# A change to a kernel

A Trainium2 kernel in Tile for eight cores. Each change is traced through the code before it is run; then its result is given, and at the end why.

## The inputs

From the reference program:

~~~python
D_MODEL = 1024
BATCH = 1
SEQ = 512
DEPTH = 1
HEAD_DIM = 64
N_HEADS_SB = 8
N_HEADS_FOX = 8
D_SB = N_HEADS_SB * HEAD_DIM
D_FOX = N_HEADS_FOX * HEAD_DIM
D_MIX = D_SB + D_FOX
D_IN = 3 * D_SB + 3 * D_FOX + N_HEADS_FOX
D_FF = 2816
D_PLE = 256
BLOCK_Q = 128
EPS = 1e-6
FFN_RES_WEIGHT = 0.5
FORGET_BIAS_INIT = 3.0
kernel_name = "hybrid_stickbreak_fox_macaron_block"
_drawn_inputs = setup_float32
def setup_float32(seed: int = 0) -> dict:
    key = jax.random.key(0)
    ks = iter(jax.random.split(key, 32))
    def dense(shape, fan_in):
        return jax.random.normal(next(ks), (DEPTH,) + shape, jnp.float32) * (fan_in ** -0.5)
    def gain(dim):
        return 1.0 + 0.02 * jax.random.normal(next(ks), (DEPTH, dim), jnp.float32)
    inp = {}
    inp["x"] = jax.random.normal(next(ks), (BATCH, SEQ, D_MODEL), jnp.float32)
    inp["p"] = jax.random.normal(next(ks), (DEPTH, BATCH, SEQ, D_PLE), jnp.float32)
    inp["ffn1_pre_g"] = gain(D_MODEL)
    inp["ffn1_w_gate"] = dense((D_MODEL, D_FF), D_MODEL)
    inp["ffn1_w_up"] = dense((D_MODEL, D_FF), D_MODEL)
    inp["ffn1_w_down"] = dense((D_FF, D_MODEL), D_FF)
    inp["ffn1_post_g"] = gain(D_MODEL)
    inp["mix_pre_g"] = gain(D_MODEL)
    inp["w_in"] = dense((D_MODEL, D_IN), D_MODEL)
    inp["b_forget"] = FORGET_BIAS_INIT + 0.5 * jax.random.normal(next(ks), (DEPTH, N_HEADS_FOX), jnp.float32)
    inp["sb_group_g"] = gain(D_SB)
    inp["fox_group_g"] = gain(D_FOX)
    inp["w_out"] = dense((D_MIX, D_MODEL), D_MIX)
    inp["mix_post_g"] = gain(D_MODEL)
    inp["ffn2_pre_g"] = gain(D_MODEL)
    inp["ffn2_w_gate"] = dense((D_MODEL, D_FF), D_MODEL)
    inp["ffn2_w_up"] = dense((D_MODEL, D_FF), D_MODEL)
    inp["ffn2_w_down"] = dense((D_FF, D_MODEL), D_FF)
    inp["ffn2_post_g"] = gain(D_MODEL)
    inp["ple_pre_g"] = gain(D_MODEL)
    inp["w_ple_gate"] = dense((D_MODEL, D_MODEL), D_MODEL)
    inp["w_ple_proj"] = dense((D_PLE, D_MODEL), D_PLE)
    inp["ple_post_g"] = gain(D_MODEL)
    return inp
def setup_float32(seed=0):
    import zlib
    import numpy as np
    out = dict(_drawn_inputs(seed))
    spreads = {}
    factors = {'ffn1_pre_g': 3.938,
     'ffn1_post_g': 5.565,
     'mix_pre_g': 3.333,
     'sb_group_g': 23.919,
     'fox_group_g': 24.442,
     'mix_post_g': 12.32,
     'ffn2_pre_g': 24.019,
     'ffn2_post_g': 37.685,
     'ple_pre_g': 33.9,
     'ple_post_g': 24.111}
    for name, (base, spread) in spreads.items():
        noise = np.random.default_rng([zlib.crc32(name.encode()), seed]).standard_normal(out[name].shape)
        drawn = base * np.exp(spread * noise) if base else spread * noise
        out[name] = __import__('jax').numpy.asarray(drawn.astype(out[name].dtype))
    for name, factor in factors.items():
        out[name] = (out[name] * factor).astype(out[name].dtype)
    return out
def setup_inputs():
    return {k: jnp.asarray(v).astype(jnp.bfloat16) for k, v in setup_float32(0).items()}
~~~

## The kernel

This version passes the check below. Parts that the changes do not touch are left out, as marked.

~~~python
import concourse.bass as bass
from concourse import mybir
from concourse.libnrt import PhysicalAddress, get_dma_mask_from_physical, logical_to_physical_core_id
AF = mybir.ActivationFunctionType
ALU = mybir.AluOpType
BF = mybir.dt.bfloat16
F16 = mybir.dt.float16
F32 = mybir.dt.float32
EPS = 1e-6
ACT_SCALE = 2.0 ** -6
NEG = -1.0e30
AGC = {1: ((0, 1), (1, 3), (3, 5), (5, 8)), 2: ((0, 1), (1, 4), (4, 8))}
RSC = ((0, 2), (2, 5), (5, 7), (7, 8))
LN_SET = "natural_log_exp_and_others"
def input_shard_spec():
    a = ("core_a", "core_b", "hbm")
    g = ("core_b", "hbm")
    spec = {
        "x": (None, "core_a", None),
        "p": (None, None, a, None),
        "b_forget": (None, a),
    }
    for n in ("ffn1", "ffn2"):
        spec[n + "_w_gate"] = (None, None, g)
        spec[n + "_w_up"] = (None, None, g)
        spec[n + "_w_down"] = (None, g, None)
    return spec
class Kernel:
    def __init__(self, tc, ins, outs, pool, pp):
        self.tc, self.nc, self.ins, self.out = tc, tc.nc, ins, outs[0]
        self.pool, self.pp = pool, pp
        self.n = 0
    def sb(self, shape, dt, name, tag=None):
        return self.pool.tile(shape, dt, name=name, tag=tag or name)
    def after(self, later, earlier):
        self.tc.add_manual_dep(
            later.ins,
            earlier.ins.name,
            mybir.DependencyInfo(mybir.DependencyClass.Sync, mybir.DependencyReason.DATA),
            reason="load order",
        )
    def mm(self, out, lhsT, rhs, start, stop, share=False):
        return self.nc.tensor.matmul(out, lhsT, rhs, start=start, stop=stop, skip_group_check=share)
    def buffers(self):
        sb = self.sb
        self.B = [self.pp.tile([128, 512], F32, name=f"bank{i}") for i in range(8)]
        self.rs = {}
        self.ag = {}
        for n in (1, 2):
            self.rs[n] = [sb([128, 4, b - a, 64], F16, f"rsin{n}_{a}") for a, b in RSC]
        self.ag[1] = [sb([128, b - a, 8, 64], F16, f"agin1_{a}") for a, b in AGC[1]]
        self.ag[2] = [sb([128, 4, b - a, 64], F16, f"agin2_{a}") for a, b in AGC[2]]
        self.oin = sb([128, 8, 64], F16, "oin")
        self.fin = [sb([128, 8, 256], BF, f"fin{i}") for i in range(2)]
    def shared(self):
        t = self.rs[1] + self.ag[1] + [self.oin] + self.ag[2] + self.rs[2] + self.fin
        return [x[:] for x in t]
    def consts(self):
        nc, sb = self.nc, self.sb
        g = nc.gpsimd
        self.identb = sb([128, 128], BF, "identb")
        self.ident = sb([128, 128], F16, "ident")
        self.onesb = sb([128, 128], BF, "onesb")
        self.blkb = sb([128, 128], BF, "blkb")
        self.eps = sb([128, 1], F32, "eps")
        self.epss = sb([128, 1], F32, "epss")
        self.un = sb([128, 128], F16, "un")
        self.negones = sb([128, 128], F16, "negones")
        self.masksb = sb([128, 128], BF, "masksb")
        self.maskfx = sb([128, 128], BF, "maskfx")
        self.tri = sb([128, 512], F16, "tri")
        self.one32 = sb([1, 1], F32, "one32")
        nc.vector.memset(self.one32[:], 1.0)
        v = nc.vector
        v.memset(self.eps[:], EPS)
        v.memset(self.epss[:], EPS * ACT_SCALE * ACT_SCALE)
        self.wrm = sb([128, 512], BF, "wrm")
        self.twosb = sb([128, 128], BF, "twosb")
        self.ones32 = sb([128, 128], F32, "ones32")
        v.memset(self.onesb[:], 1.0)
        v.memset(self.wrm[:], 0.0)
        v.memset(self.ident[:], 1.0)
        v.memset(self.twosb[:], 2.0)
        v.memset(self.ones32[:], 1.0)
        def sel(t, base, mult, step, op, fill, n=128):
            g.affine_select(out=t, in_=t, pattern=[[step, n]], compare_op=op, fill=fill, base=base, channel_multiplier=mult)
        sel(self.ident[:], 0, 1, -1, ALU.is_equal, 0.0)
        v.tensor_copy(self.identb[:], self.ident[:])
    def consts_late(self):
        nc = self.nc
        g, v = nc.gpsimd, nc.vector
        def sel(t, base, mult, step, op, fill, n=128):
            g.affine_select(out=t, in_=t, pattern=[[step, n]], compare_op=op, fill=fill, base=base, channel_multiplier=mult)
        g.memset(self.un[:], -1.0)
        sel(self.un[:], 0, 1, -1, ALU.is_ge, 0.0)
        g.memset(self.negones[:], -1.0)
        g.memset(self.masksb[:], 0.0)
        sel(self.masksb[:], 0, -1, 1, ALU.is_gt, NEG)
        g.memset(self.maskfx[:], 0.0)
        sel(self.maskfx[:], 0, 1, -1, ALU.is_ge, NEG)
        g.memset(self.tri[:], 1.0)
        sel(self.tri[:], 0, -1, 1, ALU.is_ge, 0.0, 512)
        g.memset(self.blkb[:], 0.0)
        g.memset(self.blkb[0:64, 0:64], 1.0)
        g.memset(self.blkb[64:128, 64:128], 1.0)
    def load_first(self):
        nc, sb, ins = self.nc, self.sb, self.ins
        x = ins["x"]
        self.x = [sb([128, 1024], BF, f"x{i}", f"early{i}") for i in range(2)]
        self.gpre = sb([8, 128], BF, "gpre")
        self.wg, self.wu, self.wd = {}, {}, {}
        for c in (slice(0, 512), slice(512, 1024)):
            nc.sync.dma_start(out=self.x[0][:, c], in_=x[0, 0:128, c])
        nc.sync.dma_start(out=self.x[1][:], in_=x[0, 128:256, :])
        nc.sync.dma_start(out=self.gpre[:], in_=ins["ffn1_pre_g"][0, :].rearrange("(k p) -> k p", p=128))
        self.alloc_ffn(1)
        for j in range(4):
            self.load_gu(1, j)
    def alloc_ffn(self, n):
        self.wg[n] = [self.sb([128, 2, 704], BF, f"wg{n}_{j}", f"wg{j}") for j in range(4)]
        self.wu[n] = [self.sb([128, 2, 704], BF, f"wu{n}_{j}", f"wu{j}") for j in range(4)]
        self.wd[n] = self.sb([128, 6, 1024], BF, f"wd{n}", "wd")
    def load_gu(self, n, j, gate=True, up=True):
        r = slice(j * 256, (j + 1) * 256)
        for name, w, on in (("gate", self.wg, gate), ("up", self.wu, up)):
            if on:
                src = self.ins[f"ffn{n}_w_{name}"][0, r, :].rearrange("(k p) f -> p k f", p=128)
                self.nc.sync.dma_start(out=w[n][j][:], in_=src)
    def load_down(self, n, gate=None):
        nc = self.nc
        w = self.ins[f"ffn{n}_w_down"]
        def tiles(k, m):
            return nc.sync.dma_start(out=self.wd[n][:, k:m, :], in_=w[0, k * 128:m * 128, :].rearrange("(k p) f -> p k f", p=128))
        d = tiles(0, 3)
        if gate is not None:
            self.after(d, gate)
        for h in range(2):
            nc.sync.dma_start(out=self.wd[n][h * 64:h * 64 + 64, 5, :], in_=w[0, 640:704, :])
        tiles(3, 5)
    def load_small(self):
        nc, sb, ins = self.nc, self.sb, self.ins
        names = ["ffn1_post_g", "mix_pre_g", "mix_post_g", "ffn2_pre_g", "ffn2_post_g", "ple_pre_g"]
        self.gv = sb([56, 128], BF, "gv")
        for i, n in enumerate(names):
            nc.gpsimd.dma_start(out=self.gv[i * 8:(i + 1) * 8, :], in_=ins[n][0, :].rearrange("(k p) -> k p", p=128))
        nc.gpsimd.dma_start(out=self.gv[48:56, 0:64], in_=ins["sb_group_g"][0, :].rearrange("(k p) -> k p", p=64))
        nc.gpsimd.dma_start(out=self.gv[48:56, 64:128], in_=ins["fox_group_g"][0, :].rearrange("(k p) -> k p", p=64))
        self.bfg = sb([128, 1], BF, "bfg")
        nc.gpsimd.dma_start(out=self.bfg[:], in_=ins["b_forget"][0:1, 0:1].to_broadcast([128, 1]))
    def load_own(self):
        nc, sb = self.nc, self.sb
        self.xo = sb([64, 1024], BF, "xo")
        self.pid = nc.sync.partition_id()
        nc.sync.dma_start(out=self.xo[:], in_=self.ins["x"][0, bass.ds((self.pid % 4) * 64, 64), :])
    def load_win(self, part, gate=None):
        nc, sb, ins = self.nc, self.sb, self.ins
        w = ins["w_in"]
        if part == 0:
            self.wq = sb([128, 8, 385], BF, "wq")
        for s, b in list(enumerate((0, 3, 1, 4, 2, 5)))[part * 4:part * 4 + 4]:
            d = nc.sync.dma_start(
                out=self.wq[:, :, s * 64:(s + 1) * 64],
                in_=w[0, :, bass.ds(self.pid * 64 + b * 512, 64)].rearrange("(k p) f -> p k f", p=128),
            )
            if gate is not None:
                self.after(d, gate)
                gate = None
        if part == 1:
            nc.sync.dma_start(out=self.wq[:, :, 384:385], in_=w[0, :, bass.ds(self.pid + 3072, 1)].rearrange("(k p) f -> p k f", p=128))
    def load_wout(self, gate):
        nc = self.nc
        self.wo = self.sb([128, 8, 1024], BF, "wo")
        w = self.ins["w_out"]
        for h in range(2):
            for s in range(0, 8, 4):
                r = slice(h * 512 + s * 64, h * 512 + (s + 4) * 64)
                d = nc.sync.dma_start(
                    out=self.wo[h * 64:(h + 1) * 64, s:s + 4, :], in_=w[0, r, :].rearrange("(s p) n -> p s n", p=64)
                )
                if h == 0 and s == 0:
                    self.after(d, gate)
    def load_ple(self):
        nc, sb, ins = self.nc, self.sb, self.ins
        self.wpp = sb([128, 2, 1024], BF, "wpp")
        nc.sync.dma_start(out=self.wpp[:], in_=ins["w_ple_proj"][0].rearrange("(k p) f -> p k f", p=128))
        self.gpo = sb([128, 512], BF, "gpo")
        for h in range(2):
            nc.sync.dma_start(
                out=self.gpo[h * 64:(h + 1) * 64, :],
                in_=ins["ple_post_g"][0:1, h * 512:(h + 1) * 512].to_broadcast([64, 512]),
            )
    def load_pleg(self, ks, gate=None):
        nc, sb, ins = self.nc, self.sb, self.ins
        for k in ks:
            t = sb([128, 1024], BF, f"wpg{k}", f"early{k}")
            self.wpg.append(t)
            d = nc.sync.dma_start(out=t[:], in_=ins["w_ple_gate"][0, k * 128:(k + 1) * 128, :])
            if gate is not None:
                self.after(d, gate)
                gate = None
    def rstd(self, out, ss, scale, eps):
        nc = self.nc
        self.n += 1
        t = self.sb([128, ss.shape[1]], F32, f"ln{self.n}")
        nc.scalar.activation(t[:], ss, AF.Ln, bias=eps[:, 0:1], scale=scale)
        nc.scalar.activation(out, t[:], AF.Exp, scale=-0.5)
        return t
    def warm(self, n, bank, cols=512):
        for _ in range(n):
            self.mm(self.B[bank][:, 0:cols], self.onesb[:], self.wrm[:, 0:cols], True, True)
    def prenorm_x(self):
        self.hT = self.sb([128, 8, 256], F16, "hT")
        self.gp = self.sb([128, 8], F32, "gp")
        self.rb = self.sb([128, 256], F32, "rb")
        self.xst = {}
    def stat_x(self, i):
        nc = self.nc
        a = self.sb([128, 1], F32, f"ssa{i}")
        b = self.sb([128, 1], F32, f"ssb{i}")
        j = self.sb([128, 1024], BF, f"junk{i}", f"junk{i % 2}")
        nc.scalar.activation(j[:, 0:512], self.x[i][:, 0:512], AF.Square, accum_out=a[:])
        nc.vector.tensor_tensor_reduce(
            out=j[:, 512:1024], in0=self.x[i][:, 512:1024], in1=self.x[i][:, 512:1024], scale=1.0 / 1024, scalar=EPS,
            op0=ALU.mult, op1=ALU.add, accum_out=b[:],
        )
        self.xst[i] = (a, b)
    def rstd_x(self, bank):
        nc = self.nc
        t = [self.sb([128, 1], F32, f"lnx{i}") for i in range(2)]
        r = [self.sb([128, 1], F32, f"rx{i}") for i in range(2)]
        dg = self.sb([128, 256], F32, "dgx")
        for i in range(2):
            a, b = self.xst[i]
            nc.scalar.activation(t[i][:], a[:], AF.Ln, bias=b[:, 0:1], scale=1.0 / 1024)
        for i in range(2):
            nc.scalar.activation(r[i][:], t[i][:], AF.Exp, scale=-0.5)
        for i in range(2):
            nc.vector.tensor_scalar_mul(dg[:, i * 128:i * 128 + 128], self.ident[:], r[i][:])
        self.dgx, self.rbank = dg, self.B[bank][:, 0:256]
    def spread_x(self):
        self.mm(self.rbank, self.ones32[:], self.dgx[:], True, True)
        self.nc.scalar.copy(self.rb[:], self.rbank)
    XB = (6, 7, 5, 4)
    def trans_x(self, i):
        for k in range(8):
            c = k % 2 * 256 + i * 128
            self.mm(self.B[self.XB[k // 2]][:, c:c + 128], self.x[i][:, k * 128:(k + 1) * 128], self.identb[:], True, True)
    def evac_x(self, k):
        nc, st, c = self.nc, self.B[self.XB[k // 2]], k % 2 * 256
        if k // 2 % 2 == 0:
            nc.scalar.activation(self.hT[:, k, :], st[:, c:c + 256], AF.Copy, scale=self.gp[:, k:k + 1])
        else:
            nc.vector.tensor_scalar_mul(self.hT[:, k, :], st[:, c:c + 256], self.gp[:, k:k + 1])
    def gu(self, n, ks, rhs, ms=range(6), parts=(0, 1)):
        w = (self.wg[n], self.wu[n])
        for k in ks:
            for m in ms:
                b, j, kk = self.B[m], k // 2, k % 2
                for i in parts:
                    if m < 5:
                        self.ffn = self.mm(
                            b[:, i * 256:i * 256 + 256], w[i][j][:, kk, m * 128:m * 128 + 128], rhs(k), k == 0 and i == 0, k == 7, share=True
                        )
                    else:
                        self.mm(b[i * 64:i * 64 + 64, 0:256], w[i][j][:, kk, 640:704], rhs(k), k == 0, k == 7, share=True)
    def silu(self, n, m):
        nc, b = self.nc, self.B[m]
        s = self.sb([128, 256], F16, f"silu{n}_{m}", f"silu{m}")
        p = slice(0, 128) if m < 5 else slice(64, 128)
        gate, up = (b[:, 0:256], b[:, 256:512]) if m < 5 else (b[0:64, 0:256], b[64:128, 0:256])
        if n == 1:
            gs = self.sb([128, 256], F16, f"gs{m}", f"gs{m % 2}")
            q = slice(0, gate.shape[0])
            nc.vector.tensor_mul(gs[q, :], gate, self.rb[q, :])
            gate = gs[q, :]
        nc.scalar.activation(s[p, :], gate, AF.Silu)
        if n == 1:
            z = self.sb([128, 256], F16, f"zs{m}", f"zs{m % 2}")
            (nc.vector if m == 4 else nc.gpsimd).tensor_mul(z[p, :], s[p, :], self.rb[p, :])
            s = z
        return lambda: self.glu(n, m, p, up, s)
    def glu(self, n, m, p, up, s):
        nc = self.nc
        nc.vector.scalar_tensor_tensor(out=self.act[n][m][p, :], in0=up, scalar=ACT_SCALE, in1=s[p, :], op0=ALU.mult, op1=ALU.mult)
        if m == 5:
            nc.vector.tensor_copy(self.act[n][m][0:64, :], self.act[n][m][64:128, :])
    DB = (6, 7, 5, 0, 1, 2, 3, 4)
    def down(self, n, cc, sem0, mid, head):
        nc, B = self.nc, self.B
        nd, nm = head
        def step(d, ms):
            for m in ms:
                p = slice(0, 128) if m < 5 else slice(64, 128) if d % 2 else slice(0, 64)
                self.mm(
                    B[self.DB[d]][:, 0:256], self.wd[n][p, m, d * 128:(d + 1) * 128], self.act[n][m][p, :], m == (0 if d < nd else 5), m == 4
                )
        for d in range(nd):
            step(d, range(nm))
        for d in range(8):
            step(d, range(5, 6))
        sd, c, jobs = None, 0, []
        for d in range(8):
            step(d, range(nm if d < nd else 0, 5))
            a, b = RSC[c]
            if d == a:
                sd = self.sb([128, 4, b - a, 64], F16, f"rsout{n}_{c}", f"rsout{c}")
            src, dst = B[self.DB[d]][:, 0:256].rearrange("p (s t) -> p s t", s=4), sd[:, :, d - a, :]
            if d % 2 == 1:
                self.sent = nc.scalar.copy(dst, src)
            else:
                nc.vector.tensor_copy(dst, src)
            if d == b - 1:
                jobs.append((self.rs[n][c], lambda q, t=sd: t[:, q], cc.sems[sem0 + c]))
                c += 1
                if c == 1:
                    self.exchange(cc, jobs)
                    jobs = []
            if d == 4:
                mid()
        self.exchange(cc, jobs)
    def exchange(self, cc, jobs):
        for arm in self.tc.SwitchCoreId([mybir.EngineType.Pool], n=512):
            rank = arm.logical % 8
            base, me = arm.logical - rank % 4, rank % 4
            phys = [logical_to_physical_core_id(base + q, arm.node_id_4, trn_type="TRN2") for q in range(4)]
# ... lines 326 to 328 left out
            for tile, src, sem in jobs:
# ... lines 330 to 332 left out
                if every[me]:
                    cc.remote_dma_fused([bass.RemoteDMATransfer(dma_engine_mask=every[me], pieces=t)])
                else:
                    for q in range(4):
                        cc.remote_dma_fused([bass.RemoteDMATransfer(dma_engine_mask=mask[me][q], pieces=t[q:q + 1])])
            for tile, src, sem in jobs:
                cc.wait_inc(sem, sum(bin(every[q] or mask[q][me]).count("1") for q in range(4)), acquire=[tile[:]])
    def chain_begin(self, tag, sf, st, gpost, gpp, gsq, xy):
        sb = self.sb
        ch = dict(
            tag=tag, sf=sf, st=st, gpost=gpost, gpp=gpp, gsq=gsq, xy=xy,
            u=sb([128, 8, 64], F16, f"u{tag}"),
            sq=sb([128, 8, 64], BF, f"sq{tag}"),
            xu=sb([128, 8, 64], BF, f"xu{tag}"),
        )
        if gpp is not None:
            ch["ug"] = sb([128, 8, 64], F16, f"ug{tag}")
        return ch
    def scaled(self, out, f, g, k0, k1):
        n = k1 - k0
        k = slice(k0, k1)
        self.nc.vector.tensor_mul(out[:, k, :], f.rearrange("p (k t) -> p k t", k=n), g[:, k].unsqueeze(2).to_broadcast([128, n, 64]))
    def scaled_act(self, out, bank, g, k0, k1):
        for k in range(k0, k1):
            o = (k - k0) * 64
            self.nc.scalar.activation(out[:, k, :], bank[:, o:o + 64], AF.Copy, scale=g[:, k:k + 1])
    def chain_chunk(self, ch, f, k0, k1, late=False):
        nc = self.nc
        k = slice(k0, k1)
        fk = f.rearrange("p (k t) -> p k t", k=k1 - k0)
        if not late:
            nc.scalar.activation(ch["sq"][:, k, :], fk, AF.Square)
        if ch["gpp"] is None:
            self.scaled(ch["u"], f, ch["gpost"], k0, k1)
        nc.vector.tensor_mul(ch["xu"][:, k, :], fk, ch["xy"][:, k, :])
        if ch["gpp"] is not None:
            self.scaled(ch["ug"], f, ch["gpp"], k0, k1)
        if late:
            return lambda: nc.scalar.activation(ch["sq"][:, k, :], fk, AF.Square)
    def sums_f(self, ch, k0, k1):
        for kk in range(k0, k1):
            self.mm(ch["sf"][:, 0:64], self.onesb[:], ch["sq"][:, kk, :], kk == 0, kk == 7)
    def sums_s(self, ch, k0, k1):
        st = ch["st"]
        for kk in range(k0, k1):
            self.mm(st[:, 64:128], ch["gsq"][:, kk:kk + 1].to_broadcast([128, 128]), ch["sq"][:, kk, :], kk == 0, kk == 7, share=True)
        for kk in range(k0, k1):
            self.mm(st[:, 128:192], self.twosb[:], ch["xu"][:, kk, :], False, kk == 7, share=True)
    def chain_end(self, ch, eps, xg, s0, send, early=None):
        nc, sb, tag, st = self.nc, self.sb, ch["tag"], ch["st"]
        v = nc.vector
# ... lines 384 to 386 left out
        nc.scalar.activation(rr[:], ln[:], AF.Exp, scale=-1.0)
        if early is not None:
            early()
        q = [sb([128, 64], F32, f"q{tag}{i}") for i in range(4)]
        w = sb([128, 8, 64], F16, f"w{tag}")
        def wr(a, b):
            v.tensor_mul(w[:, a:b, :], ch["ug"][:, a:b, :], r[:].unsqueeze(1).to_broadcast([128, b - a, 64]))
        pieces = AGC[int(tag[1] != "1") + 1]
        m = pieces[-1][0]
        def add(a, b):
            v.tensor_add(w[:, a:b, :], w[:, a:b, :], xg[:, a:b, :])
# ... lines 398 to 408 left out
        for i, (a, b) in enumerate(pieces):
# ... lines 410 to 412 left out
            send(i, h[:, a:b, :])
        return r, q[3]
    def chain_x(self, ch, r, x):
        nc, sb, tag = self.nc, self.sb, ch["tag"]
        v = nc.vector
        t = sb([128, 8, 64], F16, f"t{tag}")
        xn = sb([128, 8, 64], F32, f"x{tag}")
        v.tensor_mul(t[:], ch["u"][:], r[:].unsqueeze(1).to_broadcast([128, 8, 64]))
        v.tensor_add(xn[:], t[:], x[:])
        return xn
    def times(self, name, x, g, scale=1.0):
        t = self.sb([128, 8, 64], F16, name)
        self.nc.vector.scalar_tensor_tensor(
            out=t[:], in0=x[:], scalar=scale, in1=g.unsqueeze(2).to_broadcast([128, 8, 64]), op0=ALU.mult, op1=ALU.mult
        )
        return t
    def scale_pleg(self, g, ks):
        self.wpgs = [t[:].bitcast(F16) for t in self.wpg]
        for k in ks:
            self.nc.vector.tensor_scalar_mul(self.wpgs[k], self.wpg[k][:], g[:, k:k + 1])
    def gate_mm(self, out, src, ks):
        for k in ks:
            for h in range(2):
                self.mm(
                    out[h * 64:(h + 1) * 64, :], src[:, k, :], self.wpgs[k][:, h * 512:(h + 1) * 512], k == 0, k == 7, share=True
                )
    def back(self, src, dst):
        for k in range(8):
            h = k // 4
            self.mm(dst[h * 64:(h + 1) * 64, (k % 4) * 128:(k % 4 + 1) * 128], src[:, k, :], self.ident[:], True, True)
    def reduce_rs(self, n, c, bank):
        a, b = RSC[c]
        w = (b - a) * 64
        for R in range(4):
            i = self.mm(self.B[bank][:, 0:w], self.ident[:], self.rs[n][c][:, R, :, :], R == 0, R == 3)
            if R == 0:
                self.reduced = i
        return self.B[bank][:, 0:w]
    def gather(self, cc, i, src, sem):
        k = cc.remote_dma_broadcast_einops(self.ag[1][i][:], src, remote_sem=cc.sems[sem], repeat="R p k t -> S p k R t")
        cc.wait_inc(cc.sems[sem], k, acquire=[self.ag[1][i][:]])
    def hk(self, n, k):
        for i, (a, b) in enumerate(AGC[n]):
            if a <= k < b:
                if n == 2:
                    return self.ag[2][i][:, :, k - a, :]
                return self.ag[n][i][:, k - a, :, :].rearrange("p r t -> p (r t)")
    def qkv(self, scale):
        nc, B, sb = self.nc, self.B, self.sb
        def qk(k):
            h = self.hk(1, k)
            self.mm(B[0][:], self.wq[:, k, 0:128], h, k == 0, k == 7)
            self.mm(B[1][:], self.wq[:, k, 128:256], h, k == 0, k == 7)
        def vf(k):
            h = self.hk(1, k)
            for i in range(4):
                bank, o = B[2 + i // 2], (i % 2) * 129
                first = k == 0 and i % 2 == 0
                self.mm(bank[:, o:o + 129], h[:, i * 128:(i + 1) * 128], self.wq[:, k, 256:385], first, k == 7, share=True)
# ... lines 472 to 487 left out
        def zqk(j):
            self.mm(z[j], k[0:64, j * 128:(j + 1) * 128], q[0:64, j * 128:512], j != 3, False, share=True)
        def lqk(i):
            self.mm(L[i], q[64:128, i * 128:(i + 1) * 128], k[64:128, 0:(i + 1) * 128], i != 0, False, share=True)
        def lmask(i):
            self.mm(L[i][:, i * 128:(i + 1) * 128], self.identb[:], self.maskfx[:], False, True, share=True)
        def zmask(j):
            self.mm(z[j][:, 0:128], self.identb[:], self.masksb[:], False, False, share=True)
# ... lines 496 to 525 left out
    def attention(self, gate):
        nc, B, sb = self.nc, self.B, self.sb
# ... lines 528 to 530 left out
        for j in (3, 2, 1, 0):
            for jj in range(3, j, -1):
                self.mm(z[j][:, (jj - j) * 128:], self.negones[:], sp[jj][:], False, False, share=True)
            self.mm(z[j], self.un[:], sp[j][:], False, True, share=True)
        nl, nm, P, ssum = [None] * 4, [None] * 4, [None] * 4, [None] * 4
        for i in (3, 2, 1, 0):
            w = (i + 1) * 128
# ... lines 538 to 541 left out
            )
        dg = {}
        a = [sb([128, 512 - j * 128], F16, f"a{j}") for j in range(4)]
        def aexp(j):
            nc.scalar.activation(a[j][:], z[j], AF.Exp)
# ... lines 547 to 553 left out
        T = [B[0][:, 0:128], *L[1:]]
        osb, ofx = (B[1][0:64, 0:256], B[5][0:64, 0:256]), (B[6][64:128, 0:256], B[7][64:128, 0:256])
        so = sb([128, 8, 64], F16, "so")
        PT = sb([128, 4, 512], F16, "PT")
        def norm(i):
            rc = sb([128, 1], F32, f"rc{i}")
            dg[i] = sb([128, 128], F16, f"dg{i}")
            nc.vector.reciprocal(rc[:], ssum[i][:])
            nc.vector.tensor_scalar_mul(dg[i][:], self.ident[:], rc[:])
            for j in range(i + 1):
                self.mm(T[i][:, j * 128:(j + 1) * 128], P[i][:, j * 128:(j + 1) * 128], dg[i][:], True, True)
        def back(i, eng):
            src = T[i].rearrange("p (j c) -> p j c", c=128)
            dst = PT[:, 0:i + 1, i * 128:(i + 1) * 128]
            if eng is nc.scalar:
                nc.scalar.copy(dst, src)
            else:
                nc.vector.tensor_copy(dst, src)
        def pv(i):
            for j in range(i + 1):
                self.mm(ofx[i // 2][:, i % 2 * 128:i % 2 * 128 + 128], v[:, j, 64:128], PT[:, j, i * 128:(i + 1) * 128], j == 0, j == i)
        gate(range(0, 4))
        norm(3)
        gate(range(4, 5))
        norm(2)
        back(3, nc.vector)
        gate(range(5, 6))
        norm(1)
        pv(3)
        back(2, nc.vector)
        def av(j, n):
            lo = max(j * 128, n * 256)
            self.mm(osb[n][:, lo - n * 256:256], v[:, j, 0:64], a[j][:, lo - j * 128:(n + 1) * 256 - j * 128], j == n * 2 + 1, j == 0, share=True)
        av(3, 1)
        av(2, 1)
# ... lines 589 to 597 left out
        for n in (1, 0):
            nc.scalar.copy(so[0:64, n * 4:n * 4 + 4].rearrange("p s t -> p (s t)"), osb[n])
        pv(1)
        pv(0)
        self.sent = nc.vector.tensor_copy(so[64:128, 0:4].rearrange("p s t -> p (s t)"), ofx[0])
        gate(range(6, 8))
        self.warm(5, 0)
        return so
    def group_norm(self):
        nc, B, sb = self.nc, self.B, self.sb
# ... lines 608 to 618 left out
        for h in range(2):
            k = slice(h * 4, h * 4 + 4)
            nc.vector.tensor_mul(mg[:, k, :], w[:, k, :], r[:].unsqueeze(1).to_broadcast([128, 4, 64]))
        self.mg = mg
    def mix_out(self, c, bank):
        m = self.B[bank][:, 0:128]
        for dd in range(2):
            d = c * 2 + dd
            for s in range(8):
                self.mm(
                    m[:, dd * 64:dd * 64 + 64], self.wo[:, s, d * 128:(d + 1) * 128], self.mg[:, s, :],
                    s == 0 and dd == 0, s == 7, share=True,
                )
        return m
    def run(self, cc):
        nc, B, sb = self.nc, self.B, self.sb
        A, V = nc.scalar, nc.vector
        self.act = {n: [sb([128, 256], F16, f"act{n}_{m}", f"act{m}") for m in range(6)] for n in (1, 2)}
        self.load_first()
        nc.scalar.preload_act_table_set(LN_SET)
        self.consts()
        self.load_small()
        self.prenorm_x()
        self.load_own()
        self.load_down(1)
        self.load_win(0)
        self.wpg = []
        self.warm(3, 0)
        self.warm(1, 0, 256)
        self.trans_x(0)
        self.stat_x(0)
        self.warm(1, 0, 384)
        self.mm(B[1][:, 0:8], self.gpre[:], self.identb[0:8, 0:8], True, True)
        V.tensor_copy(self.gp[:], B[1][:, 0:8])
        self.trans_x(1)
        self.warm(1, 0, 256)
        for k in (0, 2, 1, 3, 4, 6, 5, 7):
            self.evac_x(k)
        self.stat_x(1)
        self.rstd_x(6)
        nc.scalar.preload_act_table(AF.Silu)
        self.consts_late()
        def h1(k):
            return self.hT[:, k, :]
        for ks, ms, part in (
            ((0, 1), range(5), 0), ((0, 1), range(5), 1), ((2, 3), range(5), 0), ((2, 3), range(5), 1), (range(4), (5,), None),
            ((4, 5), range(5), 0), ((4, 5), range(5), 1), (range(4, 8), (5,), None),
        ):
            self.gu(1, ks, h1, ms, (0, 1) if part is None else (part,))
            if part is None and 0 in ks:
                self.spread_x()
        glu = self.silu(1, 5)
        gt = sb([128, 56], F32, "gt")
        xT = sb([128, 8, 64], BF, "xT")
        xsq = sb([128, 8, 64], BF, "xsq")
        s0 = sb([128, 64], F32, "s0")
        xp = B[6][:].rearrange("p (k t) -> p k t", k=8)
        for m in range(5):
            self.gu(1, (6, 7), h1, (m,))
            last, glu = glu, self.silu(1, m)
            last()
            if m == 0:
                self.mm(B[7][:, 0:56], self.gv[:], self.identb[0:56, 0:56], True, True)
                for k in range(8):
                    self.mm(xp[:, k, :], self.xo[:, k * 128:(k + 1) * 128], self.identb[0:64, 0:64], k == 0, k == 7, share=True)
            if m == 1:
                A.copy(gt[:], B[7][:, 0:56])
                A.copy(xT[:], xp)
            if m == 2:
                A.activation(xsq[:], xT[:], AF.Square)
        glu()
        for k in range(8):
            self.mm(B[7][:, 64:128], self.onesb[:], xsq[:, k, :], k == 0, k == 7)
        A.copy(s0[:], B[7][:, 64:128])
        self.gg = gt[:, 48:56]
        g1post, gmpre, gmpost, g2pre, g2post, gppre = (gt[:, i * 8:(i + 1) * 8] for i in range(6))
        for t in (g1post, g2post):
            V.tensor_scalar_mul(t, t, 0.5)
        gpp = [sb([128, 8], F32, f"gpp{i}") for i in range(3)]
        for t, a, b, f in zip(gpp, (g1post, gmpost, g2post), (gmpre, g2pre, gppre), (1.0, 1.0, 0.5)):
            V.scalar_tensor_tensor(out=t[:], in0=a, scalar=f, in1=b, op0=ALU.mult, op1=ALU.mult)
        gph = sb([128, 8], F32, "gph")
        V.tensor_scalar_mul(gph[:], gppre, 0.5)
        gs = sb([128, 56], BF, "gs")
        V.tensor_mul(gs[:], gt[:], gt[:])
        self.negb = sb([128, 1], F32, "negb")
        V.tensor_scalar_mul(self.negb[:], self.bfg[:], -1.0)
        xy = sb([128, 8, 64], F16, "xy0")
        nc.gpsimd.tensor_mul(xy[:], xT[:], g1post.unsqueeze(2).to_broadcast([128, 8, 64]))
        xg = sb([128, 8, 64], F16, "xg0")
        nc.gpsimd.tensor_mul(xg[:], xT[:], gmpre.unsqueeze(2).to_broadcast([128, 8, 64]))
        nc.scalar.preload_act_table_set(LN_SET)
        redb = (6, 0, 1, 7)
        ch = self.chain_begin("f1", B[2], B[3], g1post, gpp[0], gs[:, 0:8], xy)
        def piece(n, c, ch=ch, redb=redb, late=False):
            return self.chain_chunk(ch, self.reduce_rs(n, c, redb[c]), *RSC[c], late=late)
        self.down(1, cc, 0, lambda: piece(1, 0), (4, 3))
        self.load_win(1, self.sent)
        self.load_pleg(range(2))
        for c in range(1, 4):
            piece(1, c)
            if c == 1:
                self.sums_f(ch, 0, 5)
                self.sums_s(ch, *RSC[0])
        self.sums_f(ch, 5, 8)
        self.sums_s(ch, 2, 8)
        self.warm(11, 4)
        r, s0 = self.chain_end(ch, self.epss, xg, s0, lambda i, h: self.gather(cc, i, h, 4 + i))
        for c in range(4):
            self.scaled(ch["u"], B[redb[c]][:, 0:(RSC[c][1] - RSC[c][0]) * 64], g1post, *RSC[c])
        gate = nc.scalar.preload_act_table(AF.Softplus)
        x1 = self.chain_x(ch, r, xT)
        x16 = sb([128, 8, 64], F16, "x16")
        nc.scalar.copy(x16[:], x1[:])
        xg = self.times("xg1", x1, g2pre)
        xy = self.times("xy1", x1, gmpost)
        self.load_pleg(range(2, 8), gate)
        self.scale_pleg(gph, range(2))
        self.qkv(lambda: self.scale_pleg(gph, range(2, 8)))
        self.alloc_ffn(2)
        self.load_wout(gate)
        self.load_gu(2, 0)
        so = self.attention(lambda ks: self.gate_mm(B[3], x16, ks))
        k = cc.remote_dma_broadcast_einops(self.oin[:], so[:], remote_sem=cc.sems[8], rearrange="R p S t -> S p R t")
        cc.wait_inc(cc.sems[8], k, acquire=[self.oin[:]])
        self.prow = sb([64, 256], BF, "prow")
        self.after(nc.sync.dma_start(out=self.prow[:], in_=self.ins["p"][0, 0, :, :]), self.sent)
# ... lines 746 to 749 left out
        self.group_norm()
        A.copy(pas[:], B[3][:])
        self.back(x16, B[1])
        A.copy(x2T[:], B[1][:])
        ch = self.chain_begin("m2", B[0], B[1], gmpost, gpp[1], gs[:, 16:24], xy)
        mb = (4, 5, 2, 3)
        for c in range(4):
# ... lines 757 to 763 left out
        r, s2 = self.chain_end(
            ch, self.eps, xg, s0, lambda i, h: jobs.append((self.ag[2][i], lambda q, h=h: h, cc.sems[9 + i])),
            lambda: [self.scaled_act(ch["u"], B[mb[c]], gmpost, c * 2, c * 2 + 2) for c in (2, 3)],
        )
        self.exchange(cc, jobs)
        pT = sb([128, 2, 64], BF, "pT")
        for j in range(2):
            self.mm(B[7][:, j * 64:j * 64 + 64], self.prow[:, j * 128:(j + 1) * 128], self.identb[0:64, 0:64], True, True)
        A.mul(pT[:], B[7][:, 0:128].rearrange("p (j t) -> p j t", j=2), 0.5)
        self.gate_mm(B[6], ch["u"], range(6))
        for h in range(2):
            self.mm(B[2][h * 64:(h + 1) * 64, 0:1], r[0:1, :], self.ident[0:1, 0:1], True, True, share=True)
            self.mm(B[2][h * 64:(h + 1) * 64, 1:2], s2[0:1, :], self.one32[0:1, 0:1], False, True, share=True)
        rs2 = sb([128, 2], F32, "rs2T")
        self.back(ch["u"], B[7])
        self.gate_mm(B[6], ch["u"], range(6, 8))
        A.copy(rs2[:], B[2][:, 0:2])
        nc.scalar.preload_act_table(AF.Silu)
        x2 = self.chain_x(ch, r, x1)
        xy = self.times("xy2", x2, g2post)
        V.scalar_tensor_tensor(out=pas[:], in0=B[6][:], scalar=rs2[:, 0:1], in1=pas[:], op0=ALU.mult, op1=ALU.add)
        V.scalar_tensor_tensor(out=x2T[:], in0=B[7][:], scalar=rs2[:, 0:1], in1=x2T[:], op0=ALU.mult, op1=ALU.add)
        s2T = sb([128, 1], F32, "s2T")
        V.tensor_scalar(out=s2T[:], in0=rs2[:, 1:2], scalar1=1.0 / 1024, scalar2=EPS, op0=ALU.mult, op1=ALU.add)
        def h2(k):
            return self.hk(2, k)
        self.gu(2, (0, 1), h2, range(5))
        self.load_down(2, self.ffn)
        self.load_ple()
        self.gu(2, (2, 3), h2, range(5))
        self.gu(2, range(8), h2, (5,))
        self.silu(2, 5)()
        for m in range(5):
            self.gu(2, (4, 5, 6, 7), h2, (m,))
            self.silu(2, m)()
        nc.scalar.preload_act_table_set("exp_and_others")
        ch = self.chain_begin("f3", None, None, g2post, None, None, xy)
        redb2 = (6, 0, 4, 2)
        self.down(2, cc, 12, lambda: piece(2, 0, ch, redb2), (2, 4))
        pb, ut, st, s1p, ppg = B[3], B[5], B[1], B[7], B[6]
        st2 = sb([128, 8, 2], BF, "st2")
        V.memset(st2[:], 1.0 / 1024)
        V.tensor_scalar_mul(st2[:, :, 1], gs[:, 32:40], 1.0 / 1024)
        two = sb([128, 1], BF, "two")
        V.memset(two[:], 2.0 / 1024)
        mhalf = sb([128, 1], F32, "mhalf")
        V.memset(mhalf[:], -0.5)
        def rpow(out, ms):
            nc.gpsimd.tensor_tensor(out=out, in0=ms, in1=mhalf[:], op=ALU.pow)
        def sums(a, b):
            for k in range(a, b):
                for h in range(2):
                    o = st[h * 64:(h + 1) * 64]
                    self.mm(o[:, 0:2], ch["sq"][:, k, :], st2[:, k, :], k == 0, k == 7, share=True)
            for k in range(a, b):
                for h in range(2):
                    o = s1p[h * 64:(h + 1) * 64]
                    self.mm(o[:, 0:1], ch["xu"][:, k, :], two[:], k == 0, k == 7, share=True)
        piece(2, 1, ch, redb2)
        sums(0, 2)
        self.gate_mm(pb, ch["u"], range(0, 2))
        sq = piece(2, 2, ch, redb2, late=True)
        piece(2, 3, ch, redb2)
        sq()
# ... lines 828 to 832 left out
        for j in range(2):
            for h in range(2):
                self.mm(
                    ppg[h * 64:(h + 1) * 64, :], pT[:, j, :], self.wpp[:, j, h * 512:(h + 1) * 512], j == 0, j == 1, share=True
                )
        sc = sb([128, 3], F32, "scp")
        V.tensor_scalar_add(sc[:, 0:1], st[:, 0:1], EPS * ACT_SCALE * ACT_SCALE)
        V.tensor_copy(sc[:, 1:2], st[:, 1:2])
        V.tensor_copy(sc[:, 2:3], s1p[:, 0:1])
        r = sb([128, 1], F32, "rf3")
        rpow(r[:], sc[:, 0:1])
        q = [sb([128, 1], F32, f"qp{i}") for i in range(2)]
        V.scalar_tensor_tensor(out=q[0][:], in0=sc[:, 1:2], scalar=r[:], in1=sc[:, 2:3], op0=ALU.mult, op1=ALU.add)
        V.scalar_tensor_tensor(out=q[1][:], in0=q[0][:], scalar=r[:], in1=s2T[:], op0=ALU.mult, op1=ALU.add)
        r3 = sb([128, 1], F32, "r3p")
        rpow(r3[:], q[1][:])
# ... lines 849 to 851 left out
        H = [slice(h * 256, h * 256 + 256) for h in range(2)]
# ... lines 853 to 858 left out
        def x3_half(c):
            V.scalar_tensor_tensor(out=x3[:, c], in0=ut[:, c], scalar=r[:], in1=x2T[:, c], op0=ALU.mult, op1=ALU.add)
# ... lines 861 to 885 left out
    def collect(self, cc, fo, H):
        nc, tc = self.nc, self.tc
        T = mybir.EngineType
# ... lines 889 to 905 left out
def kernel(tc, ins, outs):
    with tc.sbuf_pool(name="sb", bufs=1) as pool, tc.psum_pool(name="ps", bufs=1) as pp:
        k = Kernel(tc, ins, outs, pool, pp)
        k.buffers()
        with tc.manual_schedule():
            with tc.collective(replica_groups=[list(range(8))], shared_outs=k.shared(), sems=20) as cc:
                k.run(cc)
~~~

## The check

Each version is built for the chip and then run in the instruction-level simulator with its race detector on. The run must end, and the outputs must be finite and agree with the reference within bounds. A version can fail by a data race, a semaphore race, a deadlock, NaN or inf, wrong values, a read of memory that it has not written, or a refusal by the build. The simulator fills memory that was never written with NaN and refuses most reads of bytes that still belong to an earlier tile. Tile gives a tile its slot at its first write; tiles of one tag take their slots in the order in which the code first writes them, while other ready work may be reordered; a deadlock over slots is found when the kernel is built.

## Change 1, to the kernel above

~~~diff
--- before.py
+++ after.py
@@ -76,12 +76,10 @@
         v.memset(self.epss[:], EPS * ACT_SCALE * ACT_SCALE)
         self.wrm = sb([128, 512], BF, "wrm")
         self.twosb = sb([128, 128], BF, "twosb")
-        self.ones32 = sb([128, 128], F32, "ones32")
         v.memset(self.onesb[:], 1.0)
         v.memset(self.wrm[:], 0.0)
         v.memset(self.ident[:], 1.0)
         v.memset(self.twosb[:], 2.0)
-        v.memset(self.ones32[:], 1.0)
         def sel(t, base, mult, step, op, fill, n=128):
             g.affine_select(out=t, in_=t, pattern=[[step, n]], compare_op=op, fill=fill, base=base, channel_multiplier=mult)
         sel(self.ident[:], 0, 1, -1, ALU.is_equal, 0.0)
@@ -211,7 +209,8 @@
     def prenorm_x(self):
         self.hT = self.sb([128, 8, 256], F16, "hT")
         self.gp = self.sb([128, 8], F32, "gp")
-        self.rb = self.sb([128, 256], F32, "rb")
+        self.rb = self.sb([128, 2, 256], F32, "rb")
+        self.rb5 = self.sb([128, 256], F32, "rb5")
         self.xst = {}
     def stat_x(self, i):
         nc = self.nc
@@ -228,7 +227,7 @@
         nc = self.nc
         t = [self.sb([128, 1], F32, f"lnx{i}") for i in range(2)]
         r = [self.sb([128, 1], F32, f"rx{i}") for i in range(2)]
-        dg = self.sb([128, 256], F32, "dgx")
+        dg = self.sb([128, 256], F16, "dgx")
         for i in range(2):
             a, b = self.xst[i]
             nc.scalar.activation(t[i][:], a[:], AF.Ln, bias=b[:, 0:1], scale=1.0 / 1024)
@@ -238,8 +237,12 @@
             nc.vector.tensor_scalar_mul(dg[:, i * 128:i * 128 + 128], self.ident[:], r[i][:])
         self.dgx, self.rbank = dg, self.B[bank][:, 0:256]
     def spread_x(self):
-        self.mm(self.rbank, self.ones32[:], self.dgx[:], True, True)
-        self.nc.scalar.copy(self.rb[:], self.rbank)
+        act, c = self.nc.scalar, ACT_SCALE
+        self.mm(self.rbank, self.onesb[:], self.dgx[:], True, True)
+        act.copy(self.rb[:, 0, :], self.rbank)
+        act.mul(self.rb[:, 1, :], self.rbank, c)
+        act.copy(self.rb5[0:64, :], self.rbank[0:64, :])
+        act.mul(self.rb5[64:128, :], self.rbank[64:128, :], c)
     XB = (6, 7, 5, 4)
     def trans_x(self, i):
         for k in range(8):
@@ -267,23 +270,25 @@
         nc, b = self.nc, self.B[m]
         s = self.sb([128, 256], F16, f"silu{n}_{m}", f"silu{m}")
         p = slice(0, 128) if m < 5 else slice(64, 128)
+        if n == 1:
+            t = self.sb([128, 512], F16, f"gu{m}", f"gu{m % 3}")
+            if m < 5:
+                nc.vector.tensor_mul(t[:], b[:], self.rb[:].rearrange("p h t -> p (h t)"))
+                b = t
+            else:
+                nc.vector.tensor_mul(t[:, 0:256], b[:, 0:256], self.rb5[:])
+                b = t
         gate, up = (b[:, 0:256], b[:, 256:512]) if m < 5 else (b[0:64, 0:256], b[64:128, 0:256])
-        if n == 1:
-            gs = self.sb([128, 256], F16, f"gs{m}", f"gs{m % 2}")
-            q = slice(0, gate.shape[0])
-            nc.vector.tensor_mul(gs[q, :], gate, self.rb[q, :])
-            gate = gs[q, :]
         nc.scalar.activation(s[p, :], gate, AF.Silu)
-        if n == 1:
-            z = self.sb([128, 256], F16, f"zs{m}", f"zs{m % 2}")
-            (nc.vector if m == 4 else nc.gpsimd).tensor_mul(z[p, :], s[p, :], self.rb[p, :])
-            s = z
-        return lambda: self.glu(n, m, p, up, s)
-    def glu(self, n, m, p, up, s):
-        nc = self.nc
-        nc.vector.scalar_tensor_tensor(out=self.act[n][m][p, :], in0=up, scalar=ACT_SCALE, in1=s[p, :], op0=ALU.mult, op1=ALU.mult)
-        if m == 5:
-            nc.vector.tensor_copy(self.act[n][m][0:64, :], self.act[n][m][64:128, :])
+        def glu():
+            a = self.act[n][m]
+            if n == 1:
+                nc.vector.tensor_mul(a[p, :], up, s[p, :])
+            else:
+                nc.vector.scalar_tensor_tensor(out=a[p, :], in0=up, scalar=ACT_SCALE, in1=s[p, :], op0=ALU.mult, op1=ALU.mult)
+            if m == 5:
+                nc.vector.tensor_copy(a[0:64, :], a[64:128, :])
+        return glu
     DB = (6, 7, 5, 0, 1, 2, 3, 4)
     def down(self, n, cc, sem0, mid, head):
         nc, B = self.nc, self.B
@@ -660,31 +665,34 @@
         self.consts_late()
         def h1(k):
             return self.hT[:, k, :]
-        for ks, ms, part in (
-            ((0, 1), range(5), 0), ((0, 1), range(5), 1), ((2, 3), range(5), 0), ((2, 3), range(5), 1), (range(4), (5,), None),
-            ((4, 5), range(5), 0), ((4, 5), range(5), 1), (range(4, 8), (5,), None),
-        ):
-            self.gu(1, ks, h1, ms, (0, 1) if part is None else (part,))
-            if part is None and 0 in ks:
-                self.spread_x()
-        glu = self.silu(1, 5)
+        for ks, ms in (((0, 1), range(4)), ((0, 1), (4,)), ((2, 3), range(5))):
+            for part in range(2):
+                self.gu(1, ks, h1, ms, (part,))
+        self.spread_x()
+        self.gu(1, range(4), h1, (5,))
+        for part in range(2):
+            self.gu(1, (4, 5), h1, range(3), (part,))
+        self.gu(1, (6, 7), h1, range(3), (0,))
         gt = sb([128, 56], F32, "gt")
         xT = sb([128, 8, 64], BF, "xT")
         xsq = sb([128, 8, 64], BF, "xsq")
         s0 = sb([128, 64], F32, "s0")
         xp = B[6][:].rearrange("p (k t) -> p k t", k=8)
-        for m in range(5):
-            self.gu(1, (6, 7), h1, (m,))
+        glu = None
+        for m in (0, 1, 2, 5, 3, 4):
+            if m < 3:
+                self.gu(1, (6, 7), h1, (m,), (1,))
+            else:
+                self.gu(1, range(4, 8), h1, (m,))
             last, glu = glu, self.silu(1, m)
-            last()
-            if m == 0:
+            if last is not None:
+                last()
+            if m == 5:
                 self.mm(B[7][:, 0:56], self.gv[:], self.identb[0:56, 0:56], True, True)
                 for k in range(8):
                     self.mm(xp[:, k, :], self.xo[:, k * 128:(k + 1) * 128], self.identb[0:64, 0:64], k == 0, k == 7, share=True)
-            if m == 1:
                 A.copy(gt[:], B[7][:, 0:56])
                 A.copy(xT[:], xp)
-            if m == 2:
                 A.activation(xsq[:], xT[:], AF.Square)
         glu()
         for k in range(8):
~~~

### Trace

1. Hunks in diff order.
 - consts: `self.ones32` and its memset go (512 B per partition).
 - prenorm_x: `rb` becomes [128, 2, 256] F32, and `rb5` [128, 256] F32 is new.
 - rstd_x: `dgx` becomes F16.
 - spread_x: the matmul uses `onesb`, and four ScalarE reads of `rbank` (bank 6, columns 0:256) fill `rb` and `rb5`.
 - silu/glu: tags `gs{m%2}` and `zs{m%2}` go. A new tile `gu{m}` [128, 512] F16 comes under tag `gu{m % 3}`. VectorE multiplies the whole bank by `rb`, `up` is then read from that tile, and glu becomes a closure.
 - run: the matmul order changes, silu order becomes 0, 1, 2, 5, 3, 4, and the `gv`/`xo` transposes into banks 7 and 6 move to m == 5.

2. Is any reader of `ones32` left? In the printed lines only `spread_x` read it, and that line now names `self.onesb[:]`, memset to 1.0 in `consts`. The operands are BF16 stationary and F16 moving. `gu` already pairs BF16 `wg` with F16 `hT`, so that mix is one the builder takes. The F16 rounding of r, near 1, costs about 2^-11. This closes on the `v.memset(self.onesb[:], 1.0)` line.

3. Are `rb` and `rb5` fully written before use? `rb[:, 0, :]` gets r and `rb[:, 1, :]` gets r/64. `rb5[0:64]` gets r and `rb5[64:128]` gets r/64. Together they cover every byte. `spread_x()` precedes the first `silu` in the code. ScalarE reading PSUM and writing SBUF is legal. Bank 6 was filled by `trans_x` for k = 0, 1 and drained by `evac_x`. The later `xp` writes to bank 6 are ordered by Tile behind the four reads, as accesses to one tile.

4. Accumulation in the gate and up banks.
 - Parts, m = 0: part 0 gets k = 0,1; 2,3; 4,5; 6,7. Part 1 gets 0,1; 2,3; 4,5, then 6,7 in the loop.
 - m = 3: k = 0..3 for both parts, then `range(4, 8)` for both. m = 4 is the same, its first pair being issued separately.
 - m = 5: `range(4)`, then `range(4, 8)`.
 Every k is counted once.
 The start flag is `k == 0 and i == 0`, and part 0 of k = 0 precedes part 1 of k = 0 in each bank. Part 1 therefore finds clear bits and overwrites, as the Trainium skill's PSUM page describes for the first matmul of a later group on disjoint columns. For m = 5 the two halves start at partitions 0 and 64, in different quadrants, so each may use its own start. No sum is cleared midway.

5. Operands of the new VectorE work. `tensor_mul(t[:], b[:], rb...)` has one PSUM input and one SBUF input, 512 columns each, and an F16 output in SBUF. That keeps the limit of one PSUM tensor input. For m = 5, `up` is `t[64:128, 0:256]` and `s[p, :]` is rows 64:128, so both SBUF inputs start in one quadrant. For m < 5 both start at partition 0. Each is written before it is read: `t` by that multiply, `s` by Silu.

6. Values. Formerly act = up · 2^-6 · silu(gate·r) · r. Now t holds gate·r and up·r·2^-6, and act is silu(gate·r) times the second. These are the same quantity. Gate values of a few units and up values near 0.06 fit F16. For n = 2 the old `scalar_tensor_tensor` remains, and its `up` is still PSUM because `b` is rebound only under `n == 1`.

7. Slots of tag `gu{m % 3}`; the pool has `bufs=1`, so each tag has one slot.
 - m = 0: gu0. `glu` is None, so nothing follows.
 - m = 1: the code writes t1 in gu1, then `last()` runs glu(0), which reads t0.
 - m = 2: it writes t2 in gu2, then runs glu(1), which reads t1.
 - m = 5: 5 % 3 = 2, so t5 needs gu2 too. What has read t2 by then? Silu(2) has been emitted for `gate`, but `up` of m = 2 is `t2[:, 256:512]`, read only in glu(2).
 The line is `last, glu = glu, self.silu(1, m)`, followed by `last()`. The call `self.silu(1, 5)` therefore emits `nc.vector.tensor_mul(t[:, 0:256], b[:, 0:256], self.rb5[:])` before glu(2) emits `nc.vector.tensor_mul(a[p, :], up, s[p, :])`.

8. Can the slot be freed first? The release of t2 waits for all its accessors, glu(2) included. The first write of t5 waits for that release. Both are VectorE instructions, and in code order the t5 write stands ahead of glu(2). The VectorE queue is strict FIFO. The write waits for the release, the release waits for glu(2), and glu(2) stands behind the write: a cycle.
 A scheduler free to move ready work could issue glu(2) earlier and escape. However, the body runs under `with tc.manual_schedule():`, whose name says that the coded order is the order. This is the one point where the finding leans on that block.

9. Do the other slots show the same shape? m = 3 takes gu0 and t0's last reader, glu(0), was emitted at m = 1. m = 4 takes gu1 and glu(1) was emitted at m = 2. Both are clean. The removed `zs{m % 2}` tags were clean in the old order 5, 0, 1, 2, 3, 4: zs1 went to m = 5, and m = 1 took it after glu(5) had been emitted. Only the adjacency of 2 and 5 collides.

10. The remaining moves. `gt`, `xT` and `xsq` are now filled at m == 5, still before `glu()` and the `xsq` sums. Banks 6 and 7 have no other user there. Space per partition: `rb` +1024, `rb5` +1024, the three gu slots +3072, the gs and zs slots -2048, `ones32` -512 and `dgx` -512, a net +2048 B. The total cannot be formed from the printed part.

11. Weighing: arithmetic, flags, operands and written bytes agree. The one fault is tag gu2, requested by t5 while glu(2), later on the same engine, still has to read t2. It does not depend on timing if VectorE keeps the coded order, and it is met when the kernel is built. The forecast is a slot deadlock; the remaining doubt is whether the scheduler may lift glu(2) ahead.

Verdict before the run: it deadlocks (chance of passing: 14 in 100).

### Result

The version deadlocked.

~~~text
concourse.bass_interp.DeadlockException: Deadlock detected!
Tile gu5_393 (needed by I-394, InstTensorTensor from kernel.py::279) is waiting for a slot of tag 'gu2' of pool 'sb' (bufs=1); all of that tag's slots are held by gu2_380.
If the tiles on a line above must be live at the same time, raise bufs= for their tag or give some of them another tag.
Core 0, ins I-395, InstActivation from kernel.py::282 deadlocked waiting for instruction I-394, InstTensorTensor from kernel.py::279 to complete in instruction I-395
Core 0, ins I-396, InstTensorTensor from kernel.py::286 deadlocked waiting for instruction I-394, InstTensorTensor from kernel.py::279 to start in instruction I-396
Core 0, ins I-406, InstTensorCopy from kernel.py::694 deadlocked waiting for instruction I-395, InstActivation from kernel.py::282 to start in instruction I-406
Core 0, ins I-407, InstTensorCopy from kernel.py::695 deadlocked waiting for instruction I-406, InstTensorCopy from kernel.py::694 to start in instruction I-407
Core 0, ins I-408, InstActivation from kernel.py::696 deadlocked waiting for instruction I-407, InstTensorCopy from kernel.py::695 to complete in instruction I-408
Core 0, ins I-419, InstTensorTensor from kernel.py::276 deadlocked waiting for instruction I-396, InstTensorTensor from kernel.py::286 to start in instruction I-419
Core 0, ins I-420, InstActivation from kernel.py::282 deadlocked waiting for instruction I-419, InstTensorTensor from kernel.py::276 to complete in instruction I-420
Core 0, ins I-420, InstActivation from kernel.py::282 deadlocked waiting for instruction I-408, InstActivation from kernel.py::696 to start in instruction I-420
Core 0, ins I-421, InstTensorTensor from kernel.py::286 deadlocked waiting for instruction I-394, InstTensorTensor from kernel.py::279 to complete in instruction I-421
Core 0, ins I-421, InstTensorTensor from kernel.py::286 deadlocked waitin
~~~

## Trying a fix

Steps 7 and 8 found this fault: I-394 is the first write of gu5_393, gu2_380 is the tile of m = 2, and glu(2) still has to read it. The slot order must follow 0, 1, 2, 5, 3, 4; a table of three tags does that without another slot.

~~~diff
--- before.py
+++ after.py
@@ -272,5 +272,5 @@
         p = slice(0, 128) if m < 5 else slice(64, 128)
         if n == 1:
-            t = self.sb([128, 512], F16, f"gu{m}", f"gu{m % 3}")
+            t = self.sb([128, 512], F16, f"gu{m}", f"gu{(0, 1, 2, 1, 2, 0)[m]}")
             if m < 5:
                 nc.vector.tensor_mul(t[:], b[:], self.rb[:].rearrange("p h t -> p (h t)"))
~~~

In issue order the tags become gu0, gu1, gu2, gu0, gu1, gu2. The tile of m = 5 follows glu(0), that of m = 3 follows glu(1), and that of m = 4 follows glu(2), so no first write stands ahead of its slot's last reader. The space equals that of the failing version. The deadlock may have hidden a wrong value or another wait, but flags and operands held in the trace. Chance of passing: 90 in 100.

The patched version passed the check.

The run confirms that the new tag order ends the deadlock and that the forecast's fear of a hidden wrong value or wait was unfounded in the simulator; the patched version was not run on a chip. The patch cures the fault. It keeps three slots and the whole change, and adds no wait behind a later VectorE read, so it gives up nothing visible in the printed code. The printed part shows no other place to mend. The try's "must" is too strong: by the code, it is enough that neighbours in the order 0, 1, 2, 5, 3, 4 have different tags, and the table is one way to get that.

## Why change 1 failed

With one slot per tag (`bufs=1`), a tile's first write must not stand ahead of any access to the tile that holds the slot if that access can only follow the write, on the same in-order engine or through a chain of waits. Here both are on VectorE. `last, glu = glu, self.silu(1, m)` always issues the write first, so neighbours in the loop need different tags. Before the change the order 5, 0, 1, 2, 3, 4 gave neighbours opposite parity, and the `gs{m % 2}` tile was last read inside `silu` itself.

On a chip. The build stops while the instructions are being ordered, so no program exists and nothing reaches a chip.

The trace in hindsight. The forecast was right, and steps 7 and 8 decided it. Step 8 leaned on the name `tc.manual_schedule()`; the message settles that doubt, since nothing lifted glu(2) ahead. Step 9's account of the other tags agrees with the printed code, though the patched version pairs the tiles differently (0 with 5, 1 with 3, 2 with 4) and so does not test those pairs. The operand and value checks of steps 2 to 6 agree with the patched version, which passed.

To carry over. When a loop emits the next stage before the previous stage's last reader and its order is changed, list the slot tags in the new order: with one slot per tag, two neighbours that share a tag deadlock if the last reader can only run after the new tile's first write, because both stand in that order on one in-order engine or because a chain of waits leads from the write to the reader.
